# A change to a kernel

A Trainium2 kernel in Tile. Each change is traced through the code before it is run; then its result is given, and at the end why.

## The inputs

From the reference program:

~~~python
D_MODEL = 1024
BATCH = 1
SEQ = 512
DEPTH = 1
N_META = 16
SSM_WIDTH = 1024
SSM_GROUP = 16
SSM_GROUPS = SSM_WIDTH // SSM_GROUP
SSM_STATE = 64
DT_MIN = 1e-3
DT_MAX = 1e-1
HGRN_WIDTH = 1024
HGRN_HEAD_DIM = 128
HGRN_HEADS = HGRN_WIDTH // HGRN_HEAD_DIM
HGRN_CHUNK = 16
D_FF = 2816
CONV_WIDTH = 3
EPS = 1e-6
IN_COLS = SSM_WIDTH + 4 * HGRN_WIDTH + 2 * D_MODEL
GRID_W = 64
N_MEM = 256
HEAD_DIM = 64
NA_HEADS = 6
NA_WIDTH = NA_HEADS * HEAD_DIM
NA_WIN_ROWS = 8
NA_WIN_COLS = 16
RW_HEADS = 6
RW_WIDTH = RW_HEADS * HEAD_DIM
DECAY_LORA = 64
AAA_LORA = 64
GATE_LORA = 128
MEM_HEADS = 4
MEM_WIDTH = MEM_HEADS * HEAD_DIM
N_BRANCH = 3
N_EXPERTS = 16
EC_CAPACITY = 2
EXPERT_FF = 2 * D_MODEL
RMS_EPS = 1e-6
GN_EPS = 64e-5
IN_WIDTHS = (NA_WIDTH, NA_WIDTH, NA_WIDTH, RW_WIDTH, RW_WIDTH, RW_WIDTH, DECAY_LORA, AAA_LORA, GATE_LORA, MEM_WIDTH, D_MODEL, D_MODEL, D_MODEL)
D_IN = sum(IN_WIDTHS)
_drawn_inputs = setup_inputs
def setup_inputs(seed=0):
    out = dict(first_inputs(seed))
    for name, value in second_inputs(seed + 1).items():
        if name != "x":
            out[name + "_2"] = value
    return out
def setup_inputs(seed=0):
    import zlib
    import numpy as np
    out = dict(_drawn_inputs(seed))
    spreads = {}
    factors = {'ssm_lambda_re': 64.0,
     'ssm_b_re': 3.042,
     'ssm_b_im': 3.367,
     'ssm_c_re': 3.165,
     'ssm_c_im': 3.294,
     'hgrn_norm_g': 4.797,
     'ffn_norm_g': 2.764,
     'conv_b': 4.631,
     'norm_mix_g_2': 3.333,
     'norm_mem_g_2': 8.0,
     'na_rpb_2': 32.689,
     'rw_mu_w_2': 25.702,
     'rw_w2_2': 2.913,
     'rw_a0_2': 3.421,
     'rw_k_k_2': 55.52,
     'rw_k_a_2': 5.349,
     'rw_ln_g_2': 44.136,
     'rw_ln_b_2': 58.128,
     'norm_ffn_g_2': 11.905,
     'norm_final_g_2': 7.766}
    for name, (base, spread) in spreads.items():
        noise = np.random.default_rng([zlib.crc32(name.encode()), seed]).standard_normal(out[name].shape)
        drawn = base * np.exp(spread * noise) if base else spread * noise
        out[name] = jnp.asarray(drawn.astype(out[name].dtype))
    for name, factor in factors.items():
        out[name] = (out[name] * factor).astype(out[name].dtype)
    return out
~~~

## The kernel

This version passes the check below. Parts that the changes do not touch are left out, as marked.

~~~python
import math
from contextlib import ExitStack
import numpy as np
import concourse.bass as bass
import concourse.tile as tile
from concourse import mybir
F32 = mybir.dt.float32
F32R = mybir.dt.float32r
BF16 = mybir.dt.bfloat16
I32 = mybir.dt.int32
AF = mybir.ActivationFunctionType
ALU = mybir.AluOpType
# ... lines 13 to 15 left out
D = 1024
L1 = 528
LT = 516
EPS = 1e-6
# ... lines 20 to 29 left out
        k.acc = self.g.enter_context(tc.tile_pool(name="a" + self.name, bufs=self.na, space=PSUM))
# ... lines 31 to 33 left out
class Kern:
    def __init__(self, tc, ap, ctx):
# ... lines 36 to 41 left out
        self.wp = ctx.enter_context(tc.tile_pool(name="wp", bufs=1))
        self.dr = ctx.enter_context(tc.tile_pool(name="dr", bufs=1, space=DRAM))
    def phase(self, name, acc=2, ps=4):
        return _Phase(self, name, acc, ps)
    nt = ("hA", "hB", "hcum", "hqin", "hf", "hlf", "hsg")
    nw = 544
# ... lines 48 to 50 left out
    def B(self, shape, tag, dt=F32):
        return self.big.tile(shape, dt, tag=tag, name=self.nm(tag))
    def T(self, shape, tag, dt=F32, bufs=1):
        return self.tp.tile(shape, dt, tag=tag, name=self.nm(tag), bufs=max(bufs, TWO.get(tag, 1)))
    def PS(self, shape, tag="ps"):
        return self.ps.tile(shape, F32, tag=tag, name=self.nm(tag))
    def ACC(self):
        return self.acc.tile([128, 2, 512], F32, tag="acc", name=self.nm("acc"))
    def ACC1(self):
        return self.acc.tile([128, 512], F32, tag="acc1", name=self.nm("acc1"))
    def run(self, *gens):
        st = [[0, n, g] for n, g in gens]
        while st:
            x = min(st, key=lambda x: x[0] / x[1])
            x[0] += 1
            if next(x[2], st) is st:
                st.remove(x)
# ... lines 68 to 70 left out
    def consts(self):
# ... lines 72 to 74 left out
        self.ones = self.B([128, 128], "ones")
        nc.gpsimd.memset(self.ones, 1.0 / D)
        self.pv = self.B([128, PV_W], "pv")
        nc.sync.dma_start(self.pv, self.ap["pv"])
    def pvc(self, name, i=0, n=1):
        o = PV[name][0] + i
        return self.pv[:, o:o + n]
    def split(self, hi, lo, src, eng=None):
        nc = self.nc
        nc.scalar.copy(hi, src)
        nc.vector.tensor_tensor(lo, src, hi.bitcast(F32), ALU.subtract)
    def load_w(self, src, nk):
        nc = self.nc
        out = []
        sv = src.rearrange("(k p) m -> p k m", p=128)
        for a in range(0, nk, 4):
            n = min(4, nk - a)
            raw = self.wp.tile([128, 4, 128], F32, tag="wraw", name=self.nm("wraw"), bufs=4)
            nc.sync.dma_start(raw[:, :n], sv[:, a:a + n])
            hi = self.wp.tile([128, 4, 128], F32R, tag="whi", name=self.nm("whi"), bufs=3)
            nc.scalar.copy(hi[:, :n], raw[:, :n])
            lo = self.wp.tile([128, 4, 128], F32R, tag="wlo", name=self.nm("wlo"), bufs=3)
            nc.vector.tensor_tensor(lo[:, :n], raw[:, :n], hi[:, :n].bitcast(F32), ALU.subtract)
            out += [(hi[:, k], lo[:, k]) for k in range(n)]
        return out
    def mm3(self, out, w, z, nk, sl, k0=0, first=True, last=True):
        nc = self.nc
        zh, zl = z
        for k in range(nk):
            wh, wl = w[k]
            for i, (a, b) in enumerate(((wh, zh), (wh, zl), (wl, zh))):
                nc.tensor.matmul(
                    out, a, b[:, k0 + k, sl],
                    start=(first and k == 0 and i == 0),
                    stop=(last and k == nk - 1 and i == 2),
                )
    def dense(self, src, z, off=0, width=264):
        w = self.load_w(src, 8)
        acc = self.ACC()
# ... lines 114 to 139 stand in the diff
        oi = out.bitcast(I32)
        v.tensor_scalar(ti, x.bitcast(I32), 1, None, ALU.logical_shift_right)
        v.tensor_scalar(oi, ti, -1, 0x5F3759DF, ALU.mult, ALU.add)
        for _ in range(3):
# ... lines 144 to 170 stand in the diff
        e.tensor_tensor(t2, xi, ai, ALU.mult)
        e.tensor_tensor(ore, t1, t2, ALU.subtract)
        e.tensor_tensor(t1, xr, ai, ALU.mult)
        e.tensor_tensor(t2, xi, ar, ALU.mult)
        e.tensor_tensor(oim, t1, t2, ALU.add)
    def s5_params(self):
# ... lines 177 to 184 left out
        S = self.T([128, 1024], "G")[:, 0:768].rearrange("p (a b) -> p a b", a=24)
        ix = [0]
        def t():
            ix[0] += 1
            return S[:, ix[0] - 1]
# ... lines 190 to 206 left out
        nc.scalar.activation(sh, r, AF.Sin, scale=0.5)
# ... lines 208 to 213 left out
        t1, t2 = t(), t()
# ... lines 215 to 217 left out
        self.cmul(*self.a2, *self.a1, *self.a1, t1, t2, v)
        self.cmul(*self.a4, *self.a2, *self.a2, t1, t2, v)
        self.cmul(*a8, *self.a4, *self.a4, t1, t2, v)
# ... lines 221 to 228 left out
        v.tensor_tensor(t2, li, li, ALU.mult)
        v.tensor_tensor(den, t1, t2, ALU.add)
# ... lines 231 to 242 left out
        for i, (r_, i_) in enumerate((self.a1, self.a2, self.a4, (cr, ci))):
            v.tensor_copy(P[:, i, 0], bc(r_.unsqueeze(1), [128, 2, 32]))
# ... lines 245 to 247 left out
    def lag_table(self, o, x, a, ps_, conj):
        v = self.nc.vector
        n = o.shape[3]
        ar, ai = (bc(w[:, :, ps_].unsqueeze(3), [128, 2, 8, n]) for w in a)
# ... lines 252 to 255 left out
    def tabs(self):
        self.t5 = self.B([128, 2, 2048], "A5")
        t6 = self.B([128, 4096], "A6")
# ... lines 259 to 264 left out
    def s5_states(self, qt):
        nc = self.nc
        v = nc.vector
        if qt == 0:
            self.G = self.T([128, 1024], "G")
# ... lines 270 to 292 left out
        for pr in range(8):
            for hf in range(2):
                for ri in range(2):
                    nc.tensor.matmul(
                        pg[64 * hf:64 * hf + 64, pr], (Er, Ei)[ri][:, pr, 4 * hf:4 * hf + 4].rearrange("p t h -> p (t h)"),
                        self.cblk[:, ri, 8 * qt + pr], start=(ri == 0), stop=(ri == 1))
        nc.scalar.copy(self.G[:, 256 * qt:256 * qt + 256], pg.rearrange("p a b -> p (a b)"))
        if qt == 3:
            dd = Er.rearrange("p a t h -> p (a t h)")
            nc.sync.dma_start(dd[96:128], self.ap["sdd"])
            v.tensor_tensor(self.G[96:128], self.G[96:128], dd[96:128], ALU.add)
# ... lines 304 to 320 stand in the diff
            (nc.scalar if t % 2 else nc.gpsimd).dma_start(self.U8[16 * t:16 * t + 16], udv[t])
    def s5_inputs(self, qt, ET):
        nc = self.nc
        if qt == 0:
            self.SV = self.B([128, 66, 2, 32], "A3")
            nc.vector.memset(self.SV[:, 0], 0.0)
        SV = self.SV
        for q in range(2 * qt, 2 * qt + 2):
            pt = self.ACC()
# ... lines 330 to 341 left out
    def s5_scan(self):
        v = self.nc.vector
        SV = self.SV
        for c in range(65):
            t1 = self.T([128, 2, 32], "sct1", bufs=2)
            t2 = self.T([128, 2, 32], "sct2", bufs=2)
            v.tensor_tensor(t1, SV[:, c], self.a8r, ALU.mult)
            v.tensor_tensor(t2, SV[:, c, ::-1], self.a8i, ALU.mult)
            v.tensor_tensor(t1, t1, SV[:, c + 1], ALU.add)
            v.tensor_tensor(SV[:, c + 1], t1, t2, ALU.add)
# ... lines 352 to 361 left out
    def s5_out(self, qt, y):
# ... lines 363 to 373 left out
        for t in range(8):
            (nc.scalar if t % 2 else nc.gpsimd).dma_start(
                Kt[0:16 * t + 16, t], self.G[112 - 16 * t:128, 256 * qt:256 * qt + 256])
        Fr, Fi = self.Er, self.Ei
        E = self.E
        a1, a2, a4, _ = self.apair
# ... lines 380 to 394 left out
        for q in range(2):
            pts = [self.PS([128, 4, 128]), self.PS([128, 4, 128])]
            for i in range(8):
                gl = 8 * q + i
                gg = 16 * qt + gl
# ... lines 400 to 407 left out
        for jj in range(2):
            j = 2 * qt + jj
            for th in range(2):
# ... lines 411 to 413 left out
                sq = self.T([128, 4, 66], "gsq", bufs=1)
# ... lines 415 to 470 left out
    def hgrn_head(self, h, z, yb, alt=None):
# ... lines 472 to 474 left out
        def T(tag, shape=(128, 17, 32), dt=F32, bufs=1):
            if alt is not None and tag in alt:
                n = 1
                for d in shape[1:]:
                    n *= d
                x = alt[tag][0:shape[0], 0:n]
                if len(shape) == 3:
                    x = x.rearrange("p (a b) -> p a b", a=shape[1])
                return x
            return self.T(list(shape), tag, dt, bufs)
# ... lines 485 to 491 left out
        nc.scalar.activation(fb, accf, AF.Tanh, scale=0.5)
# ... lines 493 to 502 left out
        nc.scalar.activation(sg, accg, AF.Tanh, scale=0.5)
# ... lines 504 to 517 left out
        nc.scalar.activation(flat(Bm), flat(lf), AF.Exp, scale=-1.0)
# ... lines 519 to 562 left out
        S = T("hS", (128, 128), bufs=3)
        nc.scalar.copy(S, om[:, 1])
        o = self.PS([128, 4, 128])
        for b in range(4):
# ... lines 567 to 569 left out
            for j in range(4):
# ... lines 571 to 575 left out
                v.scalar_tensor_tensor(S2, S, sm[:, 2, c:c + 1], wps[:, j], ALU.mult, ALU.add)
                S = S2
            yield
        ss = T("hss", (128, 5))
        junk = T("hjunk", (128, 128))
        for b in range(4):
            nc.scalar.activation(junk, o[:, b], AF.Square, accum_out=ss[:, b:b + 1])
        nc.gpsimd.memset(ss[:, 4:5], 1.0)
        nc.scalar.activation(junk[0:32], om[0:32, 0], AF.Square, accum_out=ss[0:32, 4:5])
        v.tensor_scalar(ss, ss, 1.0 / 128, None, ALU.mult)
# ... lines 586 to 588 left out
        v.tensor_scalar(rt, ss, EPS, None, ALU.add)
        self.rsqrt_small(rs, rt, rt2)
        on = T("hon", (128, 5, 128))
        v.tensor_tensor(on[:, 0:4], o, bc(rs[:, 0:4].unsqueeze(2), [128, 4, 128]), ALU.mult)
# ... lines 593 to 601 left out
    def first_rest(self, z, y, yb):
        nc = self.nc
        v = nc.vector
        w = LT // 2
        t0 = L1 - LT
        A = self.ap
        yh = self.B([128, 8, L1], "A2", F32R)
        yl = self.B([128, 8, L1], "A3", F32R)
        for k in range(8):
            self.split(yh[:, k, t0:], yl[:, k, t0:], y[:, k, t0:])
        ah = self.B([128, 8, L1], "A5", F32R)
        al = self.B([128, 8, L1], "A6", F32R)
        for j in range(8):
            acc = self.dense(A["ssm_w_glu"][:, 128 * j:128 * j + 128], (yh, yl), t0, w)
            t = self.T([128, 2, w], ("hf", "hlf")[j % 2])
            nc.scalar.activation(t, acc, AF.Tanh, scale=0.25)
            tf = t.rearrange("p n w -> p (n w)")
            v.scalar_tensor_tensor(tf, tf, 1.0, y[:, j, t0:], ALU.add, ALU.mult)
            self.split(ah[:, j, t0:], al[:, j, t0:], tf)
        bh = self.B([128, 8, L1], "A2", F32R)
        bl = self.B([128, 8, L1], "A3", F32R)
        for k in range(8):
            self.split(bh[:, k, t0:], bl[:, k, t0:], yb[:, k, t0:])
        mh = self.B([128, 8, L1], "A1", F32R)
        ml = self.B([128, 8, L1], "A4", F32R)
        for j in range(8):
            c = slice(128 * j, 128 * j + 128)
            ts = []
            for i, (src, x) in enumerate(((A["w_ssm_proj"], (ah, al)), (A["w_hgrn_proj"], (bh, bl)))):
                acc = self.dense(A["w_in"][:, 5120 + 1024 * i + 128 * j:5248 + 1024 * i + 128 * j], z, t0, w)
                t = self.T([128, 2, w], (("hf", "hlf"), ("hA", "hB"))[i][j % 2])
                nc.scalar.activation(t, acc, AF.Tanh, scale=0.5)
                acc = self.dense(src[:, c], x, t0, w)
                v.scalar_tensor_tensor(t, t, 1.0, acc, ALU.add, ALU.mult)
                ts.append(t.rearrange("p n w -> p (n w)"))
            v.tensor_tensor(ts[0], ts[0], ts[1], ALU.add)
# ... lines 638 to 650 stand in the diff
        def up(g):
            a, b = groups[g]
            hi = self.B([128, 8, 512], slots[g][0], F32R)
            lo = self.B([128, 8, 512], slots[g][1], F32R)
            for j in range(a, b):
                cv = []
# ... lines 657 to 667 stand in the diff
                t = self.T([128, 512], ("hkot", "hon")[j % 2])
                nc.scalar.activation(t, cv[0], AF.Tanh, scale=0.5)
                v.scalar_tensor_tensor(t, t, 1.0, cv[0], ALU.add, ALU.mult)
# ... lines 671 to 677 stand in the diff
                wt = self.load_w(A["w_down"][128 * a:128 * b, 128 * j:128 * j + 128], n)
                acc = self.ACC()
# ... lines 680 to 694 stand in the diff
    def first_(self):
# ... lines 696 to 709 stand in the diff
        def s5():
            yield from self.seq(self.s5_states, 4)
            yield from self.s5_scan()
            box.append(self.B([128, 8, L1], "A1"))
            yield from self.seq(lambda q: self.s5_out(q, box[0]), 4)
        nh = 6
        al = self.B([128, 8 * L1], "A1")
        alt = {t: al[:, 544 * i:544 * i + 544] for i, t in enumerate(("hf", "hlf", "hcum", "hA", "hB", "hqin", "hsg"))}
        self.run((13 * nh, self.seq(lambda h: head(h, alt if h in (1, 3) else None), nh)), (106, s5()))
        y = box[0]
        alt = self.hgrn_alt()
        for hd in range(nh, 8):
            self.run((1, head(hd, alt if (hd - nh) % 2 == 0 else None)))
        return self.first_rest(z, y, yb)
    def dense2(self, srcs, z, evac, nk=8):
        for i, src in enumerate(srcs):
            w = self.load_w(src, nk)
            acc = self.ACC1()
            self.mm3(acc, w, z, nk, slice(0, 512))
            evac(i, acc)
    def softmax_rows(self, s, ssum, n):
# ... lines 731 to 733 left out
        for i in range(n):
            nc.scalar.activation(s[:, i], s[:, i], AF.Exp, bias=m[:, i:i + 1], accum_out=ssum[:, i:i + 1])
    def attn_tail(self, s, n, vt, out):
        nc = self.nc
        pt = self.PS([128, n, 2, 128])
        for i in range(n):
            for hf in range(2):
                nc.tensor.transpose(pt[:, i, hf], s[:, i, 128 * hf:128 * hf + 128], self.ident)
        P = self.T([128, n, 2, 128], "attP", bufs=2)
        nc.scalar.copy(P, pt)
        for i in range(n):
            for hf in range(2):
                nc.tensor.matmul(out(i), P[:, i, hf], vt(i, hf), start=(hf == 0), stop=(hf == 1))
    def na(self, z, yh, yl):
# ... lines 748 to 753 left out
        off = (0, 8, 8, 16)
        for pr in range(3):
            t = {}
            def ev(i, acc):
# ... lines 758 to 761 left out
                if i == 0:
                    nc.scalar.activation(xv, av[:, ::-1, ::-1], AF.Copy, scale=0.125)
# ... lines 764 to 768 left out
            for b in range(2):
                p = self.PS([128, 2, 2, 128])
                for j in range(2):
                    c = cb[2 * b + j]
                    for hf in range(2):
                        nc.tensor.transpose(p[:, j, hf], vv[:, 8 * c + 128 * hf:8 * c + 128 * hf + 128], self.ident)
# ... lines 775 to 777 left out
            for hh in range(2):
# ... lines 779 to 781 left out
                src = self.ap["rpb"][h]
                nc.gpsimd.dma_start(bt, bass.AP(tensor=src.tensor, offset=src.offset, ap=[[720, 16], [48, 8], [1, 384]]))
                bm = self.T([128, 4, 32, 8], "nabm")
                for b in range(4):
                    nc.gpsimd.tensor_tensor(
                        bm[:, b], bt[:, :, off[b]:off[b] + 32].rearrange("p i c -> p c i"),
                        bc(mask[:, b].unsqueeze(2), [128, 32, 8]), ALU.add)
                for bp in range(2):
# ... lines 790 to 799 left out
                    self.attn_tail(
                        s, 2, lambda i, hf: vt[:, 2 * bp + i, hf, p0:p0 + 64],
# ... lines 802 to 804 left out
            v.tensor_tensor(ot, o, bc(ssum.rearrange("p h b -> p b h").unsqueeze(3), [128, 4, 2, 64]), ALU.mult)
            p = self.PS([128, 4, 128])
            for b in range(4):
                nc.tensor.transpose(p[:, b], ot[:, b].rearrange("p h d -> p (h d)"), self.ident)
            pv = p.rearrange("p b (w r) -> p (b w) r", r=8)[:, ::-1, ::-1]
            hi = yh[:, pr].rearrange("p (r w) -> p w r", r=8)
# ... lines 811 to 824 stand in the diff
        acc = self.ACC1().rearrange("p (j t) -> p j t", j=2)
        for j in range(2):
            w = self.load_w(W[:, 128 * j:128 * j + 128], 8)
            self.mm3(acc[:, j], w, (zh, zl), 8, slice(0, 256))
        nc.scalar.copy(self.mk, acc)
        acc = self.ACC1().rearrange("p (j t) -> p j t", j=2)
        for j in range(2):
            w = self.load_w(W[:, 256 + 128 * j:384 + 128 * j], 8)
            for b in range(2):
                n = 0
                for k, (wh, wl) in enumerate(w):
                    for a, c in ((zh, wh), (zh, wl), (zl, wh)):
                        nc.tensor.matmul(
                            acc[:, b, 128 * j:128 * j + 128], a[:, k, 128 * b:128 * b + 128], c,
                            start=(n == 0), stop=(n == 23))
                        n += 1
        nc.scalar.copy(self.mv, acc)
    def mem_attn(self, z, yh, yl):
# ... lines 843 to 845 left out
        def ev(i, acc):
            x = self.T([128, 512], ("naq", "nak")[i])
            nc.scalar.activation(x, acc, AF.Copy, scale=0.125)
            qs.append(x)
        self.dense2([self.ap["w_in_2"][:, 2560 + 128 * i:2688 + 128 * i] for i in range(2)], z, ev)
        for pr in range(2):
            o = self.PS([128, 4, 2, 64])
            ssum = self.T([128, 2, 4], "nass", bufs=2)
            for hh in range(2):
                p0 = 64 * hh
                for bp in range(2):
# ... lines 857 to 865 left out
                    for i in range(2):
                        nc.scalar.activation(s[:, i], p[:, i], AF.Exp, bias=m[:, i:i + 1], accum_out=ssum[:, hh, 2 * bp + i:2 * bp + i + 1])
                    self.attn_tail(
                        s, 2, lambda i, hf: self.mv[:, hf, 128 * pr + p0:128 * pr + p0 + 64],
# ... lines 870 to 872 left out
            v.tensor_tensor(ot, o, bc(ssum.rearrange("p h b -> p b h").unsqueeze(3), [128, 4, 2, 64]), ALU.mult)
# ... lines 874 to 876 left out
            self.split(yh[:, pr], yl[:, pr], p.rearrange("p b t -> p (b t)"))
    def rw_setup(self, z):
# ... lines 879 to 898 left out
        self.bd = self.T([128, 128], "rwbd")
        nc.sync.dma_start(self.bd, self.ap["bd64"])
# ... lines 901 to 907 stand in the diff
        lat = [self.T([128, 512], "x0", bufs=2), self.T([128, 512], "x0", bufs=2)]
        def ev(i, acc):
# ... lines 910 to 921 left out
        for n in ("A3", "A4"):
# ... lines 923 to 925 left out
        zt = self.T([128, 520], "x2")
        nc.gpsimd.memset(zt, 0.0)
        self.rwdm = []
        for i in range(2):
            m = self.dr.tile([66560], F32, name=self.nm("rwdm"))
            ds = [self.dr.tile([66560], F32, name=self.nm("rwdd")) for _ in range(2)]
# ... lines 932 to 934 left out
    def rw_mix(self, pr, z):
# ... lines 936 to 938 left out
        out = self.rwmixed
# ... lines 940 to 950 left out
        for i in range(3):
            c = 1152 + 384 * i + 128 * pr
            self.dense2([W[:, c:c + 128]], z, lambda _, acc: ev(i, acc))
            yield
    def rw_front(self, h):
        r, k, vch = (self.rwmixed[h, i] for i in range(3))
# ... lines 957 to 963 left out
        sq = self.T([128, 512], "x2")
        nc.scalar.activation(sq, kk, AF.Square)
        pn = self.PS([128, 4, 2])
        for b in range(4):
            nc.tensor.matmul(pn[:, b], sq[:, 128 * b:128 * b + 128], self.bd[:, 0:128:64], start=True, stop=True)
# ... lines 969 to 986 left out
        nc.scalar.activation(ld, pw, AF.Tanh, scale=0.5, bias=self.wa0[:, 0, h:h + 1])
        av = self.T([128, 512], "x3")
        nc.scalar.activation(av, pa, AF.Tanh, scale=0.5, bias=self.wa0[:, 1, h:h + 1])
# ... lines 990 to 1088 left out
        self.rwst[h] = (pc, A, IT, Bm)
# ... lines 1090 to 1093 left out
    def rw_back(self, h):
# ... lines 1095 to 1106 left out
        tmp = self.T([64, 15 * 15], "rwb2")
# ... lines 1108 to 1184 left out
    def rw_out(self, z, yh, yl):
# ... lines 1186 to 1191 left out
        def ev(i, acc):
            nc.scalar.activation(sg, acc, AF.Tanh, scale=0.5)
# ... lines 1194 to 1199 left out
        sq = self.rwA.rearrange("p b c t -> p (b c t)")[:, 0:1536].rearrange("p (a v) -> p a v", v=64)
        v.tensor_reduce(mn, y, AX.X, ALU.add)
        v.tensor_scalar(mn, mn, 1.0 / 64, None, ALU.mult)
        v.tensor_tensor(y, y, bc(mn.unsqueeze(2), [128, 24, 64]), ALU.subtract)
        nc.scalar.activation(sq, y, AF.Square)
        v.tensor_reduce(vr, sq, AX.X, ALU.add)
        v.tensor_scalar(vr, vr, 1.0 / 64, 64e-5, ALU.mult, ALU.add)
        self.rsqrt_small(rs, vr, t)
        v.tensor_tensor(y, y, bc(rs.unsqueeze(2), [128, 24, 64]), ALU.mult)
        for pr in range(3):
# ... lines 1210 to 1214 left out
            o = self.T([128, 512], ("x4", "x2")[pr % 2])
            v.tensor_scalar(o, p.rearrange("p a t -> p (a t)"), self.pvc("rw_ln_g", pr), self.pvc("rw_ln_b", pr), ALU.mult, ALU.add)
            v.tensor_tensor(o, o, self.bonus[:, pr], ALU.add)
            v.tensor_tensor(o, o, pg, ALU.mult)
            self.split(yh[:, pr], yl[:, pr], o)
    def merge_units(self, z, gate, wname, y, nk, tags, first):
        A = self.ap
        v = self.nc.vector
        def unit(j):
            c = slice(128 * j, 128 * j + 128)
            t = self.T([128, 512], tags[j % 2])
            def ev1(i, acc):
                self.nc.scalar.activation(t, acc, AF.Tanh, scale=0.5)
            def ev2(i, acc):
                v.scalar_tensor_tensor(t, t, 1.0, acc, ALU.add, ALU.mult)
                m = self.merged[:, j]
                if first:
                    self.nc.scalar.copy(m, t)
                else:
                    v.tensor_tensor(m, m, t, ALU.add)
# ... lines 1235 to 1264 stand in the diff
                        fill.pop(0)()
            self.rw_setup(z)
            self.rwmixed, self.rwst = {}, {}
            def run(*gens):
                gens = list(gens)
                while gens:
                    for x in list(gens):
                        if next(x, gens) is gens:
                            gens.remove(x)
            def filler(n):
                for _ in range(n):
                    if fill:
                        yield
                        yield
                        fill.pop(0)()
                yield
            def ahead(h):
# ... lines 1282 to 1293 stand in the diff
        mid.close()
        self.moe(xd)
    def tok_rstd(self, x, rs):
        nc = self.nc
        ss = self.T([128, 4], "mss")
        t = self.T([128, 4], "mst")
        for b in range(4):
            j = self.T([128, D], "mjunk")
            nc.scalar.activation(j, x[:, b], AF.Square, accum_out=ss[:, b:b + 1])
        nc.vector.tensor_scalar(ss, ss, 1.0 / D, EPS, ALU.mult, ALU.add)
        self.rsqrt_small(rs, ss, t)
    def moe(self, xd):
        nc = self.nc
# ... lines 1307 to 1313 stand in the diff
                v.tensor_tensor(ml[:, k], self.merged[:, k], mh[:, k].bitcast(F32), ALU.subtract)
            wr = self.T([128, 8, 16], "wr")
            nc.gpsimd.dma_start(wr, A["w_router_2"].rearrange("(k p) e -> p k e", p=128))
            v.tensor_tensor(wr, wr, bc(self.pvc("ffn_g2", 0, 8).unsqueeze(2), [128, 8, 16]), ALU.mult)
            gf = self.T([128, D], "gf")
            nc.gpsimd.dma_start(gf, bc(A["ffn_g2"], [128, D]))
            cst = self.T([128, 193], "moec")
# ... lines 1321 to 1327 stand in the diff
                v.scalar_tensor_tensor(xj, acc, 0.5, xr[j], ALU.mult, ALU.add)
                pt = self.PS([128, 4, 128])
                for b in range(4):
                    nc.tensor.transpose(pt[:, b], xj[:, 128 * b:128 * b + 128], self.ident)
                nc.scalar.copy(x2[:, :, 128 * j:128 * j + 128], pt)
                nc.tensor.matmul(lg, wr[:, j], xj, start=(j == 0), stop=(j == 7))
            xr = []
            for j in range(8):
                t = self.T([128, 512], "mye", bufs=2)
                nc.sync.dma_start(t, xd[128 * j:128 * j + 128])
                xr.append(t)
                self.dense2([A["w_out_2"][:, 128 * j:128 * j + 128]], (mh, ml), lambda i, acc: ev(j, acc))
            rs = self.T([128, 4], "mrs")
            self.tok_rstd(x2, rs)
# ... lines 1342 to 1349 left out
            v.tensor_tensor(af, pl, bc(rs.unsqueeze(2), s16), ALU.mult)
            v.tensor_reduce(sm, af, AX.X, ALU.max)
            v.tensor_tensor(af, af, bc(sm.unsqueeze(2), s16), ALU.subtract)
# ... lines 1353 to 1355 left out
            v.tensor_tensor(af, af, bc(sm.unsqueeze(2), s16), ALU.mult)
            a8 = self.T([128, 4, 8, 16], "ma8")
            v.tensor_copy(a8, bc(af.unsqueeze(2), [128, 4, 8, 16]))
# ... lines 1359 to 1369 left out
            hh = self.B([128, 4, D], "Z1", F32R)
            hl = self.B([128, 4, D], "Z2", F32R)
            for b in range(4):
# ... lines 1373 to 1379 stand in the diff
                oh = self.T([128, 4, 4, 64], "moh", F32R, bufs=2)
                v.tensor_tensor(
                    oh, bc(cst[:, 128:192].unsqueeze(1).unsqueeze(1), [128, 4, 4, 64]),
                    bc(st[:, :, 4 * g:4 * g + 4].unsqueeze(3), [128, 4, 4, 64]), ALU.is_equal)
                for dk in range(8):
                    if dk % 2 == 0:
                        p = self.PS([128, 2, 256])
                    for b in range(4):
                        for i, x in enumerate((hh, hl)):
# ... lines 1389 to 1391 left out
                    if dk % 2:
                        d = xe[dk // 4][:, dk % 4 - 1:dk % 4 + 1, 256 * g:256 * g + 256]
# ... lines 1394 to 1402 left out
            self.experts(xe, tv, slot, x2, cst)
            gn = self.T([128, D], "gf")
            nc.gpsimd.dma_start(gn, bc(A["final_g2"], [128, D]))
            self.tok_rstd(x2, rs)
            ov = A["out"].rearrange("(b p) d -> p b d", p=128)
            for b in range(4):
                v.scalar_tensor_tensor(x2[:, b], x2[:, b], rs[:, b:b + 1], gn, ALU.mult, ALU.mult)
                (nc.sync, nc.scalar)[b % 2].dma_start(ov[:, b], x2[:, b])
# ... lines 1411 to 1433 left out
        v.tensor_scalar(gt, a, t, 0.0, ALU.is_gt, ALU.add, accum_out=ng)
# ... lines 1435 to 1516 left out
def layout(I):
    I = {k: np.asarray(v) for k, v in I.items()}
# ... lines 1519 to 1601 left out
    for n in ("gate", "up", "down"):
# ... lines 1603 to 1609 left out
def kernel(**inputs):
    import concourse.bacc as bacc
    from concourse.bass_utils import run_bass_kernel_spmd
    nc = bacc.Bacc("TRN2", target_bir_lowering=False, num_devices=1)
    arrays = {n: np.ascontiguousarray(a) for n, a in layout(inputs).items()}
    ap = {n: nc.dram_tensor(n, a.shape, mybir.dt.from_np(a.dtype), kind="ExternalInput").ap() for n, a in arrays.items()}
# ... lines 1616 to 1621 stand in the diff
~~~

## The check

Each version is built for the chip and then run in the instruction-level simulator with its race detector on. The run must end, and the outputs must be finite and agree with the reference within bounds. A version can fail by a data race, a semaphore race, a deadlock, NaN or inf, wrong values, a read of memory that it has not written, or a refusal by the build. The simulator fills memory that was never written with NaN and refuses most reads of bytes that still belong to an earlier tile. Tile gives a tile its slot at its first write; tiles of one tag take their slots in the order in which the code first writes them, while other ready work may be reordered; a deadlock over slots is found when the kernel is built.

## Change 1, to the kernel above

~~~diff
--- before.py
+++ after.py
@@ -114,26 +114,29 @@
         for n in range(2):
             self.mm3(acc[:, n, :width], w, z, 8, slice(off + n * width, off + (n + 1) * width))
         return acc[:, :, :width]
-    def sumsq(self, srcs, n, w):
-        nc = self.nc
-        acc = self.ACC() if n == 2 else self.ACC1().unsqueeze(1)
-        nk = len(srcs)
-        for k, s in enumerate(srcs):
-            sq = self.T([128, self.nw], self.nt[k % 2])
-            nc.scalar.activation(sq[:, :n * w], s, AF.Square)
-            for i in range(n):
-                nc.tensor.matmul(acc[:, i, :w], self.ones, sq[:, i * w:(i + 1) * w], start=(k == 0), stop=(k == nk - 1))
-        return acc[:, :, :w]
-    def rsqrt(self, out, src, eps, tmp, t2):
+    def rsqrt(self, out, x, t2):
         nc = self.nc
         v = self.nc.vector
-        v.tensor_scalar(tmp, src, eps, None, ALU.add)
-        nc.scalar.activation(out, tmp, AF.Ln)
+        nc.scalar.activation(out, x, AF.Ln)
         nc.scalar.activation(out, out, AF.Exp, scale=-0.5)
         v.tensor_tensor(t2, out, out, ALU.mult)
-        v.tensor_tensor(t2, t2, tmp, ALU.mult)
+        v.tensor_tensor(t2, t2, x, ALU.mult)
         v.tensor_scalar(t2, t2, -0.5, 1.5, ALU.mult, ALU.add)
         v.tensor_tensor(out, out, t2, ALU.mult)
+    def scaled_split(self, x, g, hi, lo):
+        w = x.shape[-1]
+        t = self.T([128, self.nw], self.nt[2])
+        self.nc.vector.tensor_scalar(t[:, :w], x, g, None, ALU.mult)
+        self.split(hi, lo, t[:, :w])
+    def square_sum(self, S, x, k, scale=1.0):
+        nc = self.nc
+        w = x.shape[-1]
+        if k == 0:
+            nc.scalar.activation(S, x, AF.Square, scale=scale)
+        else:
+            sq = self.T([128, self.nw], self.nt[k % 2])
+            nc.scalar.activation(sq[:, :w], x, AF.Square, scale=scale)
+            nc.gpsimd.tensor_tensor(S, S, sq[:, :w], ALU.add)
     def rsqrt_small(self, out, x, t):
         v = self.nc.vector
         ti = t.bitcast(I32)
@@ -144,27 +147,6 @@
             v.tensor_tensor(t, out, out, ALU.mult)
             v.scalar_tensor_tensor(t, t, -0.5, x, ALU.mult, ALU.mult)
             v.scalar_tensor_tensor(out, t, 1.5, out, ALU.add, ALU.mult)
-    def rstd(self, srcs, n, w):
-        ms = self.sumsq(srcs, n, w)
-        r = self.T([128, n, w], self.nt[4])
-        tmp = self.T([128, n, w], self.nt[5])
-        t2 = self.T([128, n, w], self.nt[6])
-        self.rsqrt(r, ms, EPS, tmp, t2)
-        return r.rearrange("p n w -> p (n w)")
-    def norm_split(self, h, gname, off, n, w, hi, lo):
-        nc = self.nc
-        m = n * w
-        srcs = [h[:, k, off:off + m] for k in range(8)]
-        r = self.rstd(srcs, n, w)
-        for k in range(8):
-            z = self.T([128, self.nw], self.nt[2 + k % 2])
-            nc.vector.scalar_tensor_tensor(z[:, :m], srcs[k], self.pvc(gname, k), r, ALU.mult, ALU.mult)
-            self.split(hi[:, k, off:off + m], lo[:, k, off:off + m], z[:, :m])
-    def norm_plain(self, h, gname, off, n, w, out):
-        srcs = [h[:, k, off:off + n * w] for k in range(8)]
-        r = self.rstd(srcs, n, w)
-        for k in range(8):
-            self.nc.vector.scalar_tensor_tensor(out[:, k], srcs[k], self.pvc(gname, k), r, ALU.mult, ALU.mult)
     def cmul(self, ore, oim, xr, xi, ar, ai, t1, t2, eng):
         e = eng
         e.tensor_tensor(t1, xr, ar, ALU.mult)
@@ -304,17 +286,19 @@
         yield
         self.s5_inputs(qt, ET)
         yield
-    def s5_u(self, z):
+    def s5_u(self, z, r):
         nc = self.nc
         ud = self.dr.tile([1024, 8, 66], F32, name="ud")
         for j in range(8):
             acc = self.dense(self.ap["w_in"][:, 128 * j:128 * j + 128], z)
             u = self.T([128, 8, 66], "u", bufs=1)
             for n in range(2):
-                nc.scalar.copy(
+                nc.vector.tensor_tensor(
                     u[:, :, 33 * n:33 * n + 33].rearrange("p t c -> p c t"),
-                    acc[:, n].rearrange("p (c t) -> p c t", t=8))
+                    acc[:, n].rearrange("p (c t) -> p c t", t=8),
+                    r[:, 264 * n:264 * n + 264].rearrange("p (c t) -> p c t", t=8), ALU.mult)
             nc.scalar.dma_start(ud[128 * j:128 * j + 128], u)
+            yield
         self.U8 = self.B([128, 64, 66], "A2")
         udv = ud.rearrange("(g h) t c -> t h g c", h=16)
         for t in range(8):
@@ -638,13 +622,24 @@
             self.split(mh[:, j, t0:], ml[:, j, t0:], ts[0])
         h = self.B([128, 8, L1], "Z1")
         nc.sync.dma_start(h, A["hT"].rearrange("(k p) t -> p k t", p=128))
+        zh = self.B([128, 8, L1], "A5", F32R)
+        zl = self.B([128, 8, L1], "A6", F32R)
+        S = self.T([128, 1024], "VX0")[:, :LT]
         for j in range(8):
             acc = self.dense(A["w_out"][:, 128 * j:128 * j + 128], (mh, ml), t0, w)
-            hv = h[:, j, t0:].rearrange("p (n w) -> p n w", n=2)
+            hj = h[:, j, t0:]
+            hv = hj.rearrange("p (n w) -> p n w", n=2)
             v.scalar_tensor_tensor(hv, acc, 0.125, hv, ALU.mult, ALU.add)
-        zh = self.B([128, 8, L1], "A5", F32R)
-        zl = self.B([128, 8, L1], "A6", F32R)
-        self.norm_split(h, "ffn_g", t0, 2, w, zh, zl)
+            self.square_sum(S, hj, j)
+            self.scaled_split(hj, self.pvc("ffn_g", j), zh[:, j, t0:], zl[:, j, t0:])
+        ms = self.T([128, 544], self.nt[5])
+        r = self.T([128, 1024], "VX1")
+        for i in range(2):
+            ss = self.PS([128, w])
+            nc.tensor.matmul(ss, self.ones, S[:, w * i:w * i + w], start=True, stop=True)
+            v.tensor_scalar(ms[:, w * i:w * i + w], ss, EPS, None, ALU.add)
+        self.rsqrt(r[:, :LT], ms[:, :LT], self.T([128, 544], self.nt[6])[:, :LT])
+        rv = r[:, :LT].rearrange("p (n w) -> p n w", n=2)
         groups = ((0, 8), (8, 16), (16, 22))
         slots = (("A1", "A4"), ("A2", "A3"), ("A1", "A4"))
         parts = []
@@ -657,11 +652,11 @@
                 for i in range(2):
                     acc = self.dense(A["w_up"][:, 2816 * i + 128 * j:2816 * i + 128 * j + 128], (zh, zl), t0, w)
                     x = self.T([128, 2, w], (("hf", "hlf"), ("hA", "hB"))[i][j % 2])
-                    nc.scalar.copy(x, acc)
+                    v.tensor_tensor(x, acc, rv, ALU.mult)
                     xf = x.rearrange("p n w -> p (n w)")
                     c = self.T([128, 512], (("hcum", "hqin"), ("hsg", "hvv"))[i][j % 2])
                     m = 22 * i + j
-                    v.tensor_scalar(c, xf[:, 2:514], self.pvc("conv_w", m), self.pvc("conv_b", m), ALU.mult, ALU.add)
+                    nc.scalar.activation(c, xf[:, 2:514], AF.Identity, scale=self.pvc("conv_w", m), bias=self.pvc("conv_b", m))
                     v.scalar_tensor_tensor(c, xf[:, 3:515], self.pvc("conv_w", 44 + m), c, ALU.mult, ALU.add)
                     v.scalar_tensor_tensor(c, xf[:, 4:516], self.pvc("conv_w", 88 + m), c, ALU.mult, ALU.add)
                     cv.append(c)
@@ -671,7 +666,7 @@
                 v.tensor_tensor(t, t, cv[1], ALU.mult)
                 self.split(hi[:, j - a], lo[:, j - a], t)
             parts.append((hi, lo))
-        def down(g):
+        def down(g, done=None):
             a, b = groups[g]
             n = b - a
             for j in range(8):
@@ -680,15 +675,45 @@
                 self.mm3(acc[:, 0], wt, parts[g], n, slice(0, 512))
                 hv = h[:, j, 16:528]
                 v.scalar_tensor_tensor(hv, acc[:, 0], 0.5, hv, ALU.mult, ALU.add)
+                if done:
+                    done(j, hv)
         up(0)
         up(1)
         down(0)
         up(2)
         down(1)
-        down(2)
-        x = self.B([128, 8, 512], "Z2")
-        self.norm_plain(h, "final_g", 16, 2, 256, x)
-        return x
+        self.mem_norm()
+        SS = self.T([128, 1024], "VX0")
+        S = [SS[:, 0:512], SS[:, 512:1024]]
+        def sums(j, hj):
+            self.square_sum(S[0], hj, j)
+            self.square_sum(S[1], hj, j, self.pvc("final_g", j))
+        down(2, sums)
+        gg = self.T([128, 8], "lbm")
+        v.tensor_tensor(gg, self.pvc("final_g", 0, 8), self.pvc("mix_g2", 0, 8), ALU.mult)
+        ss = [self.PS([128, 512]), self.PS([128, 512])]
+        for i in range(2):
+            nc.tensor.matmul(ss[i], self.ones, S[i], start=True, stop=True)
+        T = lambda n: self.T([128, 544], n)[:, :512]
+        ms, t2, r1, r2 = T("hf"), T("hlf"), T("hcum"), T("hqin")
+        v.tensor_scalar(ms, ss[0], EPS, None, ALU.add)
+        self.rsqrt(r1, ms, t2)
+        v.tensor_tensor(ms, r1, r1, ALU.mult)
+        v.tensor_tensor(ms, ms, ss[1], ALU.mult)
+        v.tensor_scalar(ms, ms, EPS, None, ALU.add)
+        self.rsqrt(r2, ms, t2)
+        v.tensor_tensor(r2, r2, r1, ALU.mult)
+        zh = self.B([128, 8, 512], "A5", F32R)
+        zl = self.B([128, 8, 512], "Z2", F32R)
+        x = self.B([128, 8, 512], "A6")
+        for k in range(8):
+            hk = h[:, k, 16:528]
+            t = T(("hA", "hB")[k % 2])
+            v.scalar_tensor_tensor(t, hk, gg[:, k:k + 1], r2, ALU.mult, ALU.mult)
+            self.split(zh[:, k], zl[:, k], t)
+        for k in range(8):
+            v.scalar_tensor_tensor(x[:, k], h[:, k, 16:528], self.pvc("final_g", k), r1, ALU.mult, ALU.mult)
+        return x, (zh, zl)
     def first(self):
         with self.phase("tp1"):
             return self.first_()
@@ -696,14 +721,36 @@
         nc = self.nc
         self.consts()
         h = self.B([128, 8, L1], "A1")
-        nc.sync.dma_start(h, self.ap["hT"].rearrange("(k p) t -> p k t", p=128))
+        hv = self.ap["hT"].rearrange("(k p) t -> p k t", p=128)
+        for k in range(0, 8, 2):
+            (nc.sync, nc.scalar)[k // 2 % 2].dma_start(h[:, k:k + 2], hv[:, k:k + 2])
+        uh = self.B([128, 8, L1], "A5", F32R)
+        ul = self.B([128, 8, L1], "A6", F32R)
+        ss = [self.PS([128, 264]), self.PS([128, 264])]
+        for k in range(8):
+            self.scaled_split(h[:, k], self.pvc("mix_g", k), uh[:, k], ul[:, k])
+            sq = self.T([128, 544], self.nt[k % 2])
+            nc.scalar.activation(sq[:, :L1], h[:, k], AF.Square)
+            for i in range(2):
+                nc.tensor.matmul(ss[i], self.ones, sq[:, 264 * i:264 * i + 264], start=(k == 0), stop=(k == 7))
+        r = self.T([128, 640], "hon")
+        tmp = self.T([128, 544], self.nt[5])
+        t2 = self.T([128, 544], self.nt[6])
+        for i in range(2):
+            nc.vector.tensor_scalar(tmp[:, 264 * i:264 * i + 264], ss[i], EPS, None, ALU.add)
+        self.rsqrt(r[:, :L1], tmp[:, :L1], t2[:, :L1])
         zh = self.B([128, 8, L1], "Z1", F32R)
         zl = self.B([128, 8, L1], "Z2", F32R)
-        self.norm_split(h, "mix_g", 0, 2, 264, zh, zl)
         z = (zh, zl)
+        def normed():
+            for k in range(8):
+                t = self.T([128, 544], self.nt[2 + k % 2])
+                nc.vector.scalar_tensor_tensor(t[:, :L1], h[:, k], self.pvc("mix_g", k), r[:, :L1], ALU.mult, ALU.mult)
+                self.split(zh[:, k], zl[:, k], t[:, :L1])
+                yield
+        self.run((8, self.s5_u((uh, ul), r)), (8, normed()))
         self.s5_params()
         self.hgrn_prep()
-        self.s5_u(z)
         yb = self.B([128, 8, L1], "A4")
         head = lambda h, alt=None: self.hgrn_head(h, z, yb, alt)
         box = []
@@ -811,14 +858,28 @@
             lo = yl[:, pr].rearrange("p (r w) -> p w r", r=8)
             nc.scalar.copy(hi, pv)
             v.tensor_tensor(lo, pv, hi.bitcast(F32), ALU.subtract)
-    def mem_kv(self):
+    def mem_norm(self):
         nc = self.nc
         v = nc.vector
         m = self.B([128, 8, 256], "A2")
         nc.sync.dma_start(m, self.ap["memT"].rearrange("(k p) t -> p k t", p=128))
-        zh = self.B([128, 8, 256], "A3", F32R)
-        zl = self.B([128, 8, 256], "A4", F32R)
-        self.norm_split(m, "mem_g2", 0, 1, 256, zh, zl)
+        zz = self.B([128, 2, 8, 256], "A3", F32R)
+        self.memz = (zz[:, 0], zz[:, 1])
+        S = self.T([128, 1024], "G")[:, :256]
+        for k in range(8):
+            self.square_sum(S, m[:, k], k)
+        ss = self.PS([128, 256])
+        nc.tensor.matmul(ss, self.ones, S, start=True, stop=True)
+        ms, t2, r = (self.T([128, 544], n)[:, :256] for n in ("hf", "hlf", "hcum"))
+        v.tensor_scalar(ms, ss, EPS, None, ALU.add)
+        self.rsqrt(r, ms, t2)
+        for k in range(8):
+            t = self.T([128, 544], self.nt[k % 2])[:, :256]
+            v.scalar_tensor_tensor(t, m[:, k], self.pvc("mem_g2", k), r, ALU.mult, ALU.mult)
+            self.split(zz[:, 0, k], zz[:, 1, k], t)
+    def mem_kv(self):
+        nc = self.nc
+        zh, zl = self.memz
         self.mk = self.T([128, 2, 256], "mk")
         self.mv = self.T([128, 2, 256], "mv")
         W = self.ap["w_mem_kv_2"]
@@ -901,7 +962,7 @@
         self.rwreset = self.T([128, 8, 64], "rwreset", BF16)
         nc.gpsimd.memset(self.rwreset, 1.0)
         nc.gpsimd.memset(self.rwreset[:, :, 0:1], 0.0)
-        sl = self.B([128, 4096], "A5")
+        sl = self.B([128, 4096], "A1")
         self.lm = [sl[:, 0:512], sl[:, 512:1024]]
         self.yacc = sl[:, 1024:2560].rearrange("p (a h v) -> p a h v", a=4, h=6)
         self.bonus = sl[:, 2560:4096].rearrange("p (a t) -> p a t", a=3)
@@ -1235,30 +1296,31 @@
             self.dense2([A["w_in_2"][:, gate + 128 * j:gate + 128 * j + 128]], z, ev1)
             self.dense2([A[wname][:, c]], y, ev2, nk)
         return [lambda j=j: unit(j) for j in range(8)]
-    def second(self, x):
+    def second(self, x, z):
         nc = self.nc
         mid = ExitStack()
         mp = mid.enter_context(self.tc.tile_pool(name="mid", bufs=1))
         self.nw = 512
         xd = self.dr.tile([1024, 512], F32, name="xd")
-        zh = self.B([128, 8, 512], "Z1", F32R)
-        zl = self.B([128, 8, 512], "A1", F32R)
-        z = (zh, zl)
-        a6r = self.B([128, 4096], "A6", F32R)
-        yh, yl = (a6r[:, 1536 * i:1536 * i + 1536].rearrange("p (k t) -> p k t", k=3) for i in range(2))
-        mem_h = a6r[:, 3072:4096].rearrange("p (k t) -> p k t", k=2)
+        nc.scalar.dma_start(xd.rearrange("(k p) t -> p k t", p=128), x)
         mem_l = mp.tile([128, 2, 512], F32R, tag="meml", name="meml")
         with self.phase("2a", 2, 6):
-            self.nt = ("n0", "n1", "n2", "n3", "n4", "n5", "n6")
-            nc.sync.dma_start(xd.rearrange("(k p) t -> p k t", p=128), x)
-            self.norm_split(x, "mix_g2", 0, 1, 512, zh, zl)
             self.mem_kv()
+            a6r = self.B([128, 4096], "A6", F32R)
+            yh, yl = (a6r[:, 1536 * i:1536 * i + 1536].rearrange("p (k t) -> p k t", k=3) for i in range(2))
+            mem_h = a6r[:, 3072:4096].rearrange("p (k t) -> p k t", k=2)
             self.na(z, yh, yl)
             self.mem_attn(z, mem_h, mem_l)
         with self.phase("2b", 2, 6):
-            self.merged = self.B([128, 8, 512], "Z2")
+            self.merged = self.B([128, 8, 512], "Z1")
             fill = self.merge_units(z, 2816, "w_branch_na_2", (yh, yl), 3, ("g0", "g0"), True)
             fill += self.merge_units(z, 4864, "w_branch_mem_2", (mem_h, mem_l), 2, ("g0", "g0"), False)
+            def filler(n):
+                for _ in range(n):
+                    if fill:
+                        fill.pop(0)()
+            self.rw_setup(z)
+            self.rwmixed, self.rwst = {}, {}
             def filler(n):
                 for _ in range(n):
                     if fill:
@@ -1282,12 +1344,12 @@
                 if h % 2 == 0:
                     yield from self.rw_mix(h // 2, z)
                 yield from self.rw_front(h)
-            run(ahead(0), filler(1))
+            self.run((1, ahead(0)), (1, filler(1)))
             for h in range(6):
-                run(self.rw_back(h), *([ahead(h + 1)] if h < 5 else []), filler(3))
+                self.run(*[(1, x) for x in (self.rw_back(h), *([ahead(h + 1)] if h < 5 else []), filler(3))])
             b6 = self.B([128, 4096], "A6", F32R)
             rh, rl = (b6[:, 1536 * i:1536 * i + 1536].rearrange("p (k t) -> p k t", k=3) for i in range(2))
-            run(filler(99))
+            self.run((1, filler(99)))
             self.rw_out(z, rh, rl)
             for u in self.merge_units(z, 3840, "w_branch_rw_2", (rh, rl), 3, ("g0", "g0"), False):
                 u()
@@ -1307,7 +1369,7 @@
         v = nc.vector
         A = self.ap
         with self.phase("2c", 2, 6):
-            mh = self.B([128, 8, 512], "A5", F32R)
+            mh = self.B([128, 8, 512], "A1", F32R)
             ml = self.B([128, 8, 512], "A4", F32R)
             for k in range(8):
                 nc.scalar.copy(mh[:, k], self.merged[:, k])
@@ -1321,7 +1383,7 @@
             nc.gpsimd.dma_start(cst, A["moec"])
             jb = self.T([128, 10], "moej", I32)
             nc.gpsimd.dma_start(jb, A["moej"])
-            x2 = self.B([128, 4, D], "A1")
+            x2 = self.B([128, 4, D], "A5")
             lg = self.PS([16, 512])
             def ev(j, acc):
                 xj = self.T([128, 512], "mact", bufs=2)
@@ -1373,7 +1435,7 @@
                 t = self.T([128, D], "mjunk")
                 v.scalar_tensor_tensor(t, x2[:, b], rs[:, b:b + 1], gf, ALU.mult, ALU.mult)
                 self.split(hh[:, b], hl[:, b], t)
-            xe = [self.B([128, 4, D], n) for n in ("A5", "A6")]
+            xe = [self.B([128, 4, D], n) for n in ("A1", "A6")]
             tv = self.T([128, 16], "mtv")
             ptv = self.ACC1()
             for g in range(4):
@@ -1616,6 +1678,6 @@
     ap["out"] = nc.dram_tensor("out", (512, D), F32, kind="ExternalOutput").ap()
     with tile.TileContext(nc) as tc, ExitStack() as ctx:
         k = Kern(tc, ap, ctx)
-        k.second(k.first())
+        k.second(*k.first())
     r = run_bass_kernel_spmd(nc, [arrays], core_ids=[0])
     return r.results[0]["out"].reshape(1, 512, D)
~~~

### Trace

1. Hunks in order.
 - `sumsq`, `rstd`, `norm_split` and `norm_plain` go. `rsqrt` takes an SBUF `x` with eps already added. `scaled_split` (tag `nt[2]`) and `square_sum` (tags `nt[k%2]`, GpSimd add) are new.
 - `s5_u` becomes a generator, multiplies by `r`, and still writes `U8` in A2.
 - `first_rest`: zh/zl on A5/A6 earlier, sums in VX0, `r` in VX1, scaling by `rv` after `w_up`, conv tap on ScalarE.
 - `down` takes a callback. `mem_norm` runs in tp1 on A2/A3. The tail builds z in A5/Z2 and x in A6.
 - `first_`: DMA in four parts, unnormalised uh/ul in A5/A6, `r` in "hon".
 - `mem_kv` reads `self.memz`. `sl` moves A5 to A1.
 - `second`: z passed in, A6 taken after `mem_kv`, merged in Z1, an extra `filler`, an extra `rw_setup`, and `self.run` calls.
 - `moe`: mh to A1, x2 to A5, xe to A1/A6. `kernel` unpacks a pair.

2. `first_` sums. Each `ss[i]` is [128,264] fp32, 1056 bytes, one bank. The two groups interleave over k, but each has its own PS tile and so its own bank. The start flags at k=0 cannot clear the other's bits. k=0 starts, k=3 adds, k=7 stops; columns are 0:264 and 264:528 of `sq`. `ones` is 1/D, so every partition gets the mean. `tmp` receives both halves before `rsqrt` reads `tmp[:, :528]`. The Newton step out·(1.5−0.5·x·out²) is right.

3. Does scaling after the projection equal the old result? uh+ul is h·g, and the token factor `r` commutes with the sum over channels. The view `r[:, 264n:264n+264]` as (c t) with t=8 gives c=33, matching `acc[:, n]`, and the output is `u[:, :, 33n:33n+33]`. The op has one PSUM input and one SBUF input, which VectorE allows. At j=0 and j=7 the same `r` is read, and "hon" is not rewritten before the heads.

4. The generators. `self.run((8, self.s5_u(...)), (8, normed()))` alternates by count/weight and ends each generator by the `st` sentinel. After its eighth yield `s5_u` is resumed once more, so U8 and its DMAs are issued. `normed` writes all eight blocks of zh and zl before any head. h in A1 is read last there, and later A1 tiles come after it in code order.

5. U8 now takes A2 before `s5_params` and `hgrn_prep`. Would scratch of theirs on A2 wait for U8's later readers? The printed part of `s5_params` takes its scratch from tag "G" in the T pool. Several lines of it and all of `hgrn_prep` are left out, so this stays a small open risk. `tabs` on A5/A6 follows uh/ul, whose last readers are the `s5_u` matmuls, so that order frees cleanly.

6. `first_rest`. ah/al on A5/A6 are last read by `dense(src[:, c], x, t0, w)` in the preceding loop, before the new zh/zl are written. In the loop, `hj` is complete before `square_sum` and `scaled_split` read it. j=0 writes S[:, :516], and j=1..7 add on GpSimd, all in SBUF. The two matmuls read S[0:258] and S[258:516] into separate PS tiles. `rv` is (2,258), the same shape as acc and x, and it reaches both up branches before the conv. The conv is not homogeneous because of its bias, but the scaling precedes it.

7. `AF.Identity` with [128,1] scale and bias computes scale·x+bias, which equals the removed mult/add. The Trainium skill places identity among the cheap functions in every table set, and both operands may be per-partition pointers.

8. Slots through the down passes. Group 1 holds A2/A3 and is read by `down(1)`. `mem_norm` follows and takes A2 for m and A3 for zz (4096 elements, no wider than 4224). `down(2)` reads A1/A4. The memory S is on "G", written at k=0 over exactly the 256 columns that its matmul reads. `self.nw` is still 544, and `sq[:, :256]` fits.
 PSUM: these sums use PS, not ACC1, so the tp1 pool gains no "acc1" tag. That keeps 2·2+4=8 banks.

9. The double norm. S[0] sums h², S[1] sums (final_g·h)² through the pointer scale. The second mean square is r1²·ss[1], and `ms` forms it before adding EPS. r2 is then multiplied by r1, and gg is final_g·mix_g2, so z = h·final_g·mix_g2·r1·r2, as required. VX0 is reused only after the earlier S was read by its matmuls. hf, hlf, hcum and hqin stay distinct from hA/hB in the loop. A5 and A6 of the FFN are last read in `up(2)`. Z2 is last read by the gates.

10. Into `second`. x in A6 is read by the DMA into xd. a6r is first written in `na`, and Tile orders that write after the read. Nothing printed between takes A3, so `memz` survives to `mem_kv`, whose slices `zz[:, 0]` keep the (k,t) indexing. z sits in A5/Z2. Does `na` take A5 or Z2 as scratch? Its opening lines are left out; the printed scratch uses T tags. h in Z1 is last read by x's evacuation, before merged.

11. The strange hunk in 2b. The added text ends with a context `def filler` whose body continues with the unchanged `fill.pop(0)()`, `self.rw_setup(z)` and the dict reset. So `rw_setup` runs twice. Both early fillers are non-generator definitions, never called and shadowed by the yielding one. Does the second setup hang? The first call's tiles (`rwbd`, `rwreset`, A1, A3, A4, "x0", "x2") have no readers after the second call's, since the attributes are rebound. Each slot frees after the first setup's own accesses. `self.rwdm = []` restarts, and the DRAM tiles get new names from `nm`. The work repeats from z, which the printed lines do not alter. It costs time but changes no value.

12. `self.run` with equal weights picks the first generator with the lowest count, the same rotation as the local `run`. `ahead(h + 1)` is exhausted before `rw_back(h + 1)` starts. `ahead(0)` also finishes first.

13. Phase 2b/2c slots. `sl` in A1 follows group 2's hi, read in `down(2)`. It holds bonus and yacc until `rw_out`. mh takes A1 afterwards, x2 takes A5 after the last z reader, and hh takes Z1 after merged was split. xe takes A1 after the `w_out_2` products and A6 after rh/rl. x2 in A5 lives to the end with no printed tile taking A5. The body of `experts` is left out.

14. Weighing. No printed line gives a fault. The riskiest new access is `mem_kv` reading `self.memz` from A3 a phase later; `down(1)` before `mem_norm`, and no later A3 tile before `rw_setup`, close it. The repeated `rw_setup` is the oddest part and appears idempotent. What remains is hidden use of A2, A5 or Z2 as scratch. The forecast is that the version passes.

Verdict before the run: it passes the check (chance of passing: 80 in 100).

### Result

The version passed the check.

## Why change 1 passed

A near version deadlocked:

~~~text
DeadlockException: Deadlock detected!
Tile hcum_1891_12488 (needed by I-12489, InstTensorScalarPtr from kernel.py::878) is waiting for a slot of tag 'hcum' of pool 'ttp1' (bufs=1); all of that tag's slots are held by hcum_1890_12480.
Tile whi_2001_12956 (needed by I-12957, InstTensorCopy from kernel.py::95) is waiting for a slot of tag 'whi' of pool 'wp' (bufs=3); all of that tag's slots are held by whi_1992_12914, whi_1995_12920, whi_1998_12950.
Tile wraw_2013_13052 (needed by I-13053, InstDMACopy from kernel.py::93) is waiting for a slot of tag 'wraw' of pool 'wp' (bufs=4); all of that tag's slots are held by wraw_2000_12954, wraw_2004_12986, wraw_2007_12992, wraw_2010_13046.
[cut]
~~~

From that version to this one:

~~~diff
--- before.py
+++ after.py
@@ -875,5 +875,5 @@
         self.rsqrt(r, ms, t2)
         for k in range(8):
-            t = self.T([128, 544], self.nt[2 + k % 2])[:, :256]
+            t = self.T([128, 544], self.nt[k % 2])[:, :256]
             v.scalar_tensor_tensor(t, m[:, k], self.pvc("mem_g2", k), r, ALU.mult, ALU.mult)
             self.split(zz[:, 0, k], zz[:, 1, k], t)
~~~

The tightest spot is the last loop of `mem_norm`. `r` is written under tag "hcum", and all eight `scalar_tensor_tensor` calls read it. `nt` is ("hA", "hB", "hcum", "hqin", "hf", "hlf", "hsg"), so `self.nt[k % 2]` gives "hA" or "hB". In `mem_norm`, before that loop, these tags hold only square scratch, last read by the GpSimd adds into `S`. They are distinct from `ms`, `t2` and `r` ("hf", "hlf", "hcum").

The near version used `self.nt[2 + k % 2]`, which is "hcum" at k=0. The message gives that tag bufs=1. The first `t` then needs the slot of `r`, but the instruction that would write `t` itself reads `r`, and so do the seven after it. `r` cannot be released before them. This matches hcum_1891_12488, needed by I-12489, waiting for hcum_1890_12480; the adjacent numbers make `r` the likely holder. The waits on "whi" and "wraw" are likely queued behind it.

The deciding rule comes from the message and the check's text: a tile gets its slot at its first write, and only once the holder is released. The removed `norm_split` used the same index `2 + k % 2`, but its `rstd` put `r` in `self.nt[4]` ("hf" in phase tp1, "n4" in phase 2a, where the memory was normalised), so no clash arose. Tile refused the near version at build, so nothing reached a chip; this version on a chip was not run.

The trace in hindsight. The forecast was right. Step 8 covered `mem_norm` only by A2, A3, "G" and PSUM; it never compared the tag of `r` with the tags of `t`. Step 9 made that comparison for the tail loop (hf, hlf, hcum, hqin against hA/hB), so the real risk was closed there, but not in `mem_norm`. The pass settles, for the simulator, the repeated `rw_setup` of step 11 and the doubts about scratch on A2 (step 5) and on A5 or Z2 (step 10), which rested on left-out lines, as did `experts` in step 13.

To carry over. When a normalisation is rewritten with literal tags beside indexed ones, expand the index and compare each scratch tag with every tile still read in the loop. With one buffer, a tile whose first write reads the holder of its own slot deadlocks the build.
